# A change to a kernel

A Trainium2 kernel in raw Bass. Each change is traced through the code before it is run; then its result is given, and at the end why.

## The inputs

From the reference program:

~~~python
D_MODEL = 1024
BATCH = 1
SEQ = 256
DEPTH = 2
MEM_LEN = 256
HEAD_DIM = 64
LRU_WIDTH = 256
LRU_BLOCKS = 4
LRU_BLOCK = LRU_WIDTH // LRU_BLOCKS
CONV_WIDTH = 4
LRU_C = 8.0
FOX_HEADS = 8
FOX_WIDTH = FOX_HEADS * HEAD_DIM
RET_HEADS = 4
RET_WIDTH = RET_HEADS * HEAD_DIM
MIX_WIDTH = LRU_WIDTH + FOX_WIDTH + RET_WIDTH
SPLIT_SIZES = (LRU_WIDTH, LRU_WIDTH, FOX_WIDTH, FOX_WIDTH, FOX_WIDTH, FOX_HEADS, RET_WIDTH, RET_WIDTH, RET_WIDTH, RET_WIDTH)
IN_WIDTH = sum(SPLIT_SIZES)
CROSS_HEADS = 4
CROSS_HEAD_DIM = D_MODEL // CROSS_HEADS
D_FF = ((8 * D_MODEL + 3 * 256 - 1) // (3 * 256)) * 256
Q_BLOCK = 128
RET_CHUNK = 128
ROPE_THETA = 10000.0
EPS = 1e-6
NSA_HEADS = 8
NSA_KV_HEADS = 2
CMP_LEN = 32
CMP_STRIDE = 16
CMP_HIDDEN = 256
SLC_LEN = 64
SLC_TOPN = 16
NSA_WINDOW = 512
FORCE_SCORE = 1e4
SB_HEADS = 4
SWA_HEADS = 4
SWA_KV_HEADS = 2
SWA_WINDOW = 128
NUM_BUCKETS = 32
MAX_DISTANCE = 128
N_BIAS_HEADS = NSA_HEADS + SWA_HEADS
D_FF_2 = 2816
NORM_EPS = 1e-6
def setup_inputs(seed=0):
    out = dict(first_inputs(seed))
    for name, value in second_inputs(seed + 1).items():
        if name != "x":
            out[name + "_2"] = value
    return out
def setup_inputs(seed=0):
    import zlib
    import numpy as np
    out = dict(_drawn_inputs(seed))
    spreads = {}
    factors = {'post_mix_g': 2.709,
     'b_rg': 8.0,
     'b_ig': 8.0,
     'pre_cross_g': 3.152,
     'post_cross_g': 2.76,
     'pre_ffn_g': 2.673,
     'post_ffn_g': 3.909,
     'ffn1_norm_2': 8.0,
     'mix_norm_2': 8.0,
     'nsa_q_norm_2': 8.0,
     'nsa_k_norm_2': 8.0,
     'nsa_cmp_k_w1_2': 2.901,
     'nsa_cmp_k_w2_2': 2.865,
     'swa_q_norm_2': 8.0,
     'swa_k_norm_2': 8.0,
     'swa_sinks_2': 42.338,
     'ffn2_norm_2': 8.0}
    for name, (base, spread) in spreads.items():
        noise = np.random.default_rng([zlib.crc32(name.encode()), seed]).standard_normal(out[name].shape)
        drawn = base * np.exp(spread * noise) if base else spread * noise
        out[name] = __import__('jax').numpy.asarray(drawn.astype(out[name].dtype))
    for name, factor in factors.items():
        out[name] = (out[name] * factor).astype(out[name].dtype)
    return out
~~~

## The kernel

This version passes the check below. Parts that the changes do not touch are left out, as marked.

~~~python
from contextlib import ExitStack, contextmanager
import numpy as np
import concourse.bass as bass
from concourse import mybir
F32 = mybir.dt.float32
F32R = mybir.dt.float32r
I32 = mybir.dt.int32
ACT = mybir.ActivationFunctionType
ALU = mybir.AluOpType
AX = mybir.AxisListType
P = 128
D = 1024
KT = D // P
S = 256
ST = S // P
DEPTH = 2
HD = 64
EPS = 1e-6
FF = 2816
FT = FF // P
BIG = -8e30
LOWEST = -3e38
COLS = 256
SLOT = KT * COLS
HK = KT // 2
RING = 4
N_CMP = (S - 32) // 16 + 1
# ... lines 28 to 33 left out
    at, out = 0, {}
# ... lines 35 to 38 left out
SM1, SM1_W = columns(pre_mix=KT, post_mix=KT, pre_cross=KT, post_cross=KT, pre_ffn=KT, post_ffn=KT,
                     conv_w=8, conv_b=2, b_rg=2, b_ig=2, lam=2, fox_b=1, w_rg=256, w_ig=256)
# ... lines 41 to 45 left out
class Counter:
    def __init__(self, loops, name, step=1):
        self.loops, self.name, self.step = loops, name, step
        self.sem = loops.nc.alloc_semaphore(name)
        self.done = 0
        loops.counters.append(self)
    def did(self, instruction):
        instruction.then_inc(self.sem, self.step)
        self.done += self.step
        return self.at(self.done)
    def at(self, value):
        return Mark(self, value, tuple(self.loops.open))
    def now(self):
        return self.at(self.done)
class Mark:
    def __init__(self, counter, value, loops):
        self.counter, self.value, self.loops = counter, value, loops
    def number(self):
        out = self.value
        for loop in self.loops:
# ... lines 66 to 76 left out
    def keep(self, label, mark):
        self.found["keep " + label] = mark.value - self.start[mark.counter.name]
        self.kept[label] = mark.counter
    def last(self, label, counter):
        off = self.known.get("keep " + label, 0)
        return counter.at(self.start[counter.name] + off - self.adds(counter.name))
# ... lines 83 to 87 left out
    def run(self, rounds, engines=mybir.ALL_ENGINES):
        loop = Loop(self.n, self.known)
        self.n += 1
        for c in self.counters:
            loop.start[c.name] = c.done
        for e in self.engines:
            e.passed.clear()
            e.settle()
        with self.nc.Fori(0, rounds, engines=engines) as i:
            loop.i = i
            self.open.append(loop)
            yield loop
            self.open.pop()
        for e in self.engines:
            e.passed.clear()
        for c in self.counters:
            add = c.done - loop.start.get(c.name, 0)
            loop.found[c.name] = add
            c.done = loop.start.get(c.name, 0) + rounds * add
        if self.final:
            assert loop.found == loop.known, f"loop {loop.key} adds otherwise than counted"
        else:
            loop.known.update(loop.found)
class Engine:
    def __init__(self, loops, eng, name):
        self.eng, self.counter, self.passed = eng, Counter(loops, "steps_" + name), {}
        self.settled = loops.nc.alloc_semaphore("settled_" + name)
        loops.engines.append(self)
    def wait(self, *marks):
        for m in marks:
            if m is None:
                continue
            if isinstance(m, (list, tuple)):
                self.wait(*m)
                continue
            key = (m.counter.name, m.loops)
            if m.value <= self.passed.get(key, 0):
                continue
            self.passed[key] = m.value
            self.eng.wait_ge(m.counter.sem, m.number())
    def did(self, instruction):
        return self.counter.did(instruction)
    def settle(self):
        self.eng.sem_inc(self.settled)
    def now(self):
        return self.counter.now()
def build(nc, A, known, final):
    L = Loops(nc, known, final)
    pe, act, dve, pool = (Engine(L, e, n) for e, n in (
        (nc.tensor, "pe"), (nc.scalar, "act"), (nc.vector, "dve"), (nc.gpsimd, "pool")))
    T, AC, V, G = nc.tensor, nc.scalar, nc.vector, nc.gpsimd
    def sb(name, shape, dt=F32):
        return nc.alloc_sbuf_tensor(name, shape, dt)[tuple(slice(None) for _ in shape)]
    def sb_at(name, shape, dt, offset):
        return nc.alloc_sbuf_tensor_at(name, shape, dt, offset=offset)[tuple(slice(None) for _ in shape)]
# ... lines 143 to 145 left out
    proj = sb_at("proj", [P, 13, 2, COLS], F32, base)
    gates = sb_at("gates", [P, 24, S], F32, base + 13 * 2048)
    hid_hi = sb_at("hid_hi", [P, FT, S], F32R, base)
    hid_lo = sb_at("hid_lo", [P, FT, S], F32R, base + FT * 1024)
    lru_at = [base + 13 * 2048 + n * 2048 for n in range(8)]
    xc, lru_r, lru_i, lru_a, lru_t, lru_u, lru_h, lru_g = (
        sb_at(f"lru{n}", [P, 2, S], F32, at) for n, at in enumerate(lru_at))
    mem_hi = sb_at("mem_hi", [P, KT, S], F32R, base + 13 * 2048 + 24 * 1024)
    mem_lo = sb_at("mem_lo", [P, KT, S], F32R, base + 13 * 2048 + 24 * 1024 + 8192)
    table = sb_at("table", [P, 12, S], F32, base + 13 * 2048 + 24 * 1024)
    raw = [sb(f"raw{r}", [P, HK, COLS]) for r in range(RING)]
    w_hi = [sb(f"w_hi{r}", [P, HK, COLS], F32R) for r in range(RING)]
    w_lo = [sb(f"w_lo{r}", [P, HK, COLS], F32R) for r in range(RING)]
    x = sb("x", [P, KT, S])
    xn = sb("xn", [P, KT, S])
    xn_hi, xn_lo = sb("xn_hi", [P, KT, S], F32R), sb("xn_lo", [P, KT, S], F32R)
    y_hi, y_lo = sb("y_hi", [P, KT, S], F32R), sb("y_lo", [P, KT, S], F32R)
    sq = sb("sq", [P, KT, S])
    con = sb("con", [P, CON_W])
    ones = sb("ones", [P, P])
# ... lines 166 to 171 stand in the diff
    stat = sb("stat", [P, 8, 32])
    f8 = act_t[0:8]
    tbl34 = sb("tbl34", [34, 12])
    avg = sb("avg", [P, P])
    eps_t = sb("eps_t", [P, 2])
    kv_c = sb("kv_c", [P, 16 + 2 * HD])
    rows_8 = sb_at("rows_8", [8, 8 * P], F32, base + 45056)
# ... lines 179 to 184 stand in the diff
    acc = [two(bank[i]) for i in range(2, 6)]
    misc = [two(bank[6]), two(bank[7])]
# ... lines 187 to 189 left out
    used = Counter(L, "halves_used")
    hi_done, lo_done = Counter(L, "halves_hi"), Counter(L, "halves_lo")
# ... lines 192 to 197 left out
    with nc.Fori(1, 2 * N_SLOTS // RING, engines=[mybir.EngineType.SP]) as i:
        for r in range(RING):
            nc.sync.wait_ge(lo_done.sem, i * RING + (r - RING + 1))
            load(i * RING + r, r)
    def split():
        for _ in range(2):
            m = hi_done.done
            r = m % RING
            loaded[r].done += 16
            free = used.at(m - RING + 1) if m >= RING else None
            act.wait(loaded[r].now(), free)
            hi = hi_done.did(AC.activation(w_hi[r], raw[r], ACT.Copy))
            dve.wait(hi, free)
            lo_done.did(V.tensor_tensor(w_lo[r], raw[r], w_hi[r].bitcast(F32), ALU.subtract))
    def halves(ahead=True):
# ... lines 213 to 216 left out
        for half in range(2):
            m = used.done
            pe.wait(lo_done.at(m + 1))
            yield half, m % RING
            assert used.done == m + 1
    def products(out, lhs, rhs, first):
        for j, (a, b) in enumerate([(lhs[0], rhs[0]), (lhs[0], rhs[1]), (lhs[1], rhs[0])]):
            m = T.matmul(out, a, b, start=first and j == 0, stop=True, skip_group_check=True)
# ... lines 225 to 232 stand in the diff
                                 [t[:, half * HK + k, :] for t in (hi, lo)], half == 0 and k == 0 and ct == cts[0])
            got = used.did(m)
        return got
    def slot_rows(out, hi, lo, ahead=True):
        for half, r in halves(ahead):
            for rt in range(ST):
                for k in range(HK):
                    m = products(out[:, rt, :], [t[:, half * HK + k, rt * P:(rt + 1) * P] for t in (hi, lo)],
                                 tile(r, k, slice(0, COLS)), half == 0 and k == 0 and rt == 0)
            got = used.did(m)
        return got
# ... lines 244 to 247 left out
    x_in = got_x.did(G.dma_start(x, A["x"]))
    got_mem = Counter(L, "got_mem", 16)
    mem_in = got_mem.did(G.dma_start(xn, A["mem"]))
# ... lines 251 to 266 left out
    for h in range(12):
        pe.wait(vec_out.get(h - 2))
        m = pe.did(T.matmul(bank[h % 2][:, 0:VEC], bcast[:, h, :], onehot, start=True, stop=True))
        dve.wait(m)
# ... lines 271 to 365 stand in the diff
    mem_g = c("mem_g")
# ... lines 367 to 385 stand in the diff
    C3 = float(TWO_PI - C1 - C2)
# ... lines 387 to 393 left out
    for out, quarter in ((sin, 0.0), (cos, 0.25)):
# ... lines 395 to 406 left out
        m = dve.did(V.tensor_scalar(red, red, -float(np.float32(3.1415925)), None, ALU.max))
# ... lines 408 to 413 stand in the diff
    def slot_of(t, n):
        return t[:, bass.ds(n, 1), :, :].rearrange("p o a s -> p (o a) s")
# ... lines 416 to 418 left out
    with L.run(DEPTH) as layer:
        l = layer.i
        sm = lambda name: small[:, SM1[name]]
        pool.wait(pe.now(), act.now(), dve.now())
        small_in = got_small.did(G.dma_start(small[:, 0:SM1_W], A["small1"][bass.ds(l, 1)].rearrange("o p c -> (o p) c")))
# ... lines 424 to 450 stand in the diff
        a = act.did(AC.activation(f8[:, 1, :], f8[:, 1, :], ACT.Ln, bias=one[0:8]))
# ... lines 452 to 454 left out
        m = dve.did(V.tensor_tensor_scan(f8[:, 1, :], ones_row, f8[:, 0, :], 0.0, ALU.mult, ALU.add))
# ... lines 456 to 469 stand in the diff
            w = lambda n: small[:, SM1["conv_w"].start + 2 * n + ct:SM1["conv_w"].start + 2 * n + ct + 1]
# ... lines 471 to 478 left out
        for dst, name in ((misc[0], "w_rg"), (misc[1], "w_ig")):
            for ct in range(2):
                m = T.matmul(dst[:, ct, :], sm(name)[:, ct * P:(ct + 1) * P], xc[:, ct, :], start=True, stop=True)
        gated = pe.did(m)
        act.wait(gated)
        for dst, src, b in ((lru_r, misc[0], "b_rg"), (lru_i, misc[1], "b_ig")):
# ... lines 485 to 499 left out
        for ct in range(2):
# ... lines 501 to 514 left out
        for ct in range(2):
            m = dve.did(V.tensor_tensor_scan(lru_h[:, ct, :], lru_a[:, ct, :], lru_u[:, ct, :], 0.0, ALU.mult, ALU.add))
# ... lines 517 to 522 stand in the diff
            pe.wait(read.get(h - 2))
# ... lines 524 to 529 left out
        def fox_scores(h):
            q, k = proj[head_rows(h), h // 4, (h // 2) % 2, :], proj[head_rows(h), 2 + h // 4, (h // 2) % 2, :]
            out = acc[h % 2].rearrange("p a s -> p (a s)")
            pe.wait(scored.get(h - 2))
# ... lines 534 to 536 left out
        def fox_softmax(h, ready):
# ... lines 538 to 540 left out
            dve.wait(ready, transposed.get(h - 2))
# ... lines 542 to 558 left out
        def causal_transpose(n, lg, dst_bank, dst, ready, free):
            pe.wait(ready, free)
# ... lines 561 to 587 left out
        for n, src in enumerate((rq, rk)):
# ... lines 589 to 593 left out
            dve.wait(act.now())
# ... lines 595 to 599 left out
        read = {}
        for h in range(4):
            q, k = lru_a[head_rows(h), h // 2, :], lru_t[head_rows(h), h // 2, :]
            b = acc[h % 2].rearrange("p a s -> p (a s)")
            pe.wait(read.get(h - 2))
            T.matmul(b[:, 0:S], k[:, 0:P], q[:, :], start=True, stop=True)
            m = pe.did(T.matmul(b[:, S:S + P], k[:, P:S], q[:, P:S], start=True, stop=True))
            dve.wait(m, read.get(("v", h - 2)))
# ... lines 608 to 610 left out
            pe.wait(read[h])
# ... lines 612 to 614 left out
        act.wait(read[("v", 3)])
# ... lines 616 to 628 left out
        m = dve.did(V.tensor_tensor(yr, yr, rinv, ALU.mult))
# ... lines 630 to 644 stand in the diff
            pe.wait(act.now())
        scored, transposed, valued, ysplit, probs, pTs = {}, {}, {}, {}, {}, {}
        for n in range(4 + 2):
            if n < 4:
                h = n
                pe.wait(scored.get(h - 2))
# ... lines 651 to 656 left out
                dve.wait(m, scored.get(h - 2))
# ... lines 658 to 660 left out
                act.wait(m, transposed.get(h - 2))
# ... lines 662 to 672 left out
            if 1 <= n < 5:
                h = n - 1
                pe.wait(probs[h], pTs.get(h - 1))
# ... lines 676 to 680 left out
                act.wait(transposed[h], valued.get(h - 2))
                pTs[h] = act.did(AC.activation(probT[h % 2][:, 0, :], bank[4 + h % 2], ACT.Copy))
            if n >= 2:
                h = n - 2
                pe.wait(pTs[h], ysplit.get(h - 2))
# ... lines 686 to 688 left out
                                     probT[h % 2][:, 0, kt * S:(kt + 1) * S], start=kt == 0, stop=kt == 1)
# ... lines 690 to 699 stand in the diff
    got_table.did(G.dma_start(table[:, 0:11, :], by_row[:, 0:11 * VEC].rearrange("p (h v) -> p h v", v=VEC)[:, :, 0:S]))
    table_in = got_table.did(G.dma_start(table[:, 11, :], by_row[:, 11 * VEC:11 * VEC + S]))
    got_y2 = x_ready
    with L.run(DEPTH) as layer:
        l = layer.i
        sm = lambda name: small[:, SM2[name]]
        pool.wait(pe.now(), act.now(), dve.now())
        small_in = got_small.did(G.dma_start(small[:, 0:SM2_W], A["small2"][bass.ds(l, 1)].rearrange("o p c -> (o p) c")))
# ... lines 708 to 739 stand in the diff
                    a = [t[:, half * HK + k, :] for t in (hi, lo)]
                    products(out[:, 0, :], tile(r, k, slice(0, P)), a, half == 0 and k == 0)
                    for rt in range(ST):
                        mm = products(out[:, 1, rt * P:(rt + 1) * P], [t[:, rt * P:(rt + 1) * P] for t in a],
                                      tile(r, k, slice(P, 2 * P)), False)
                got = used.did(mm)
            return got
        norm_n = [0]
        root_read = [None, None]
        def squares(tiles, ready):
            n, w = norm_n[0], tiles.shape[1]
            norm_n[0] += 1
            dst = sq[:, 2 * (n % 4):2 * (n % 4) + w, :]
            act.wait(ready, squares_read.get(n - 4))
            return n, act.did(AC.activation(dst, tiles, ACT.Square))
        squares_read, roots_read = {}, {}
        def head_norm(tiles, gain, squared):
# ... lines 757 to 759 left out
            pe.wait(m, roots_read.get(n - 2))
# ... lines 761 to 796 left out
        def cmp_hidden(which, part):
            pe.wait(parts[which], parts.get(("hid", 0)))
# ... lines 799 to 810 left out
        def cmp_out(which):
            w2 = small[:, SM2["w2v" if which else "w2k"]].rearrange("p (t d) -> p t d", t=2)
            pe.wait(parts[("hid", which)])
            for g in range(2):
                for t in range(2):
# ... lines 816 to 818 left out
                    else:
                        mm = T.matmul(misc[1][0:N_CMP, 0, g * HD:(g + 1) * HD], h, w2[:, t, :], start=t == 0, stop=t == 1)
# ... lines 821 to 826 left out
        def cmp_k_norm(ready):
# ... lines 828 to 831 left out
            dve.wait(m)
# ... lines 833 to 839 stand in the diff
        head_norm(proj[:, 0, :, :], sm("nsa_q"), s0)
# ... lines 841 to 844 left out
        project(6)
# ... lines 846 to 852 stand in the diff
        cmp_hidden(1, 0)
        project(8, slot_rows)
        head_norm(proj[:, 7, 0:1, :], sm("swa_k"), s4)
# ... lines 856 to 872 stand in the diff
            pe.wait(free[n % 2])
            pending.append((n, slot_T(dense[n % 2], xn_hi, xn_lo)))
# ... lines 875 to 882 stand in the diff
            e.wait(pe.now(), act.now(), dve.now())
        def nsa_scores(h):
# ... lines 885 to 887 left out
            pe.wait(scored.get(h - 1))
            for b in range(2):
                k, out = proj[pr, 2, b, :], bank[2 + b]
                T.matmul(out[:, 0:S], q[:, P:S], k, start=True, stop=True)
                mm = T.matmul(out[:, S:S + P], q[:, 0:P], k[:, 0:P], start=True, stop=True)
# ... lines 893 to 898 left out
        def nsa_exps(h, ready):
            lg = logit[h % 2]
            s6 = stat[:, 0:4, 8 * (h % 2):8 * (h % 2) + 6]
            dve.wait(ready, transposed.get(h - 2))
# ... lines 903 to 914 left out
        def nsa_weights(h, ready):
            lg = logit[h % 2]
            s6 = stat[:, 0:4, 8 * (h % 2):8 * (h % 2) + 6]
            dve.wait(ready, gate_ready)
# ... lines 919 to 969 left out
        scored, transposed, valued, ysplit, pTs, read = {}, {}, {}, {}, {}, {}
# ... lines 971 to 1048 left out
        def sb_sums(h, ready):
            ab = bank[5]
            pe.wait(ready, read.get(("a", h - 1)))
# ... lines 1052 to 1060 left out
            act.wait(m, read.get(("v", h - 2)))
            read[("w", h)] = act.did(AC.activation(probT[1][:, h % 2, 0:384], zt, ACT.Exp))
        def sb_values(h):
            o = bank[7]
            pe.wait(read[("w", h)], read.get(("y", h // 2 - 1)))
# ... lines 1066 to 1069 left out
        for n in range(4 + 2):
# ... lines 1071 to 1081 left out
                sb_sums(n, sp)
            if n >= 2:
# ... lines 1084 to 1089 stand in the diff
        up_banks = [dense[0], dense[1], acc[0]]
        with L.run(2) as loop:
            for half in range(2):
                b = loop.i * 4 + half * 2
                before = loop.last("merged1", dve.counter) if half == 0 else low
                pe.wait(before)
                for part, r in halves():
                    for k in range(HK):
                        n = 0 if part == 0 else 1 + k // 2
                        for ct in range(2):
                            mm = products(up_banks[n][:, ct, :], tile(r, k, slice(ct * P, (ct + 1) * P)),
# ... lines 1101 to 1103 left out
                act.wait(gates_read if half else loop.last("gates_read1", dve.counter))
# ... lines 1105 to 1107 left out
                dve.wait(got, before, sg)
# ... lines 1109 to 1117 left out
                hh = act.did(AC.activation(xn_hi[:, bass.ds(b, 2), :], t3[0], ACT.Copy))
                dve.wait(hh)
                low = dve.did(V.tensor_tensor(xn_lo[:, bass.ds(b, 2), :], t3[0],
                                              xn_hi[:, bass.ds(b, 2), :].bitcast(F32), ALU.subtract))
                if half:
# ... lines 1123 to 1132 stand in the diff
    pool.wait(out_done)
# ... lines 1134 to 1155 left out
    half = HD // 2
# ... lines 1157 to 1169 left out
def lay_out(a):
# ... lines 1171 to 1177 left out
    at = [0]
    def put(block):
        for half in range(2):
# ... lines 1181 to 1185 left out
    def ffn(gate, up, down):
        for c in range(0, FF, COLS):
            put(pair(gate[:, c:c + COLS]))
            put(pair(up[:, c:c + COLS]))
        for j in range(FT // 2):
            put(pair(down[2 * j * P:2 * (j + 1) * P]))
# ... lines 1192 to 1211 left out
        for name, src in (("conv_b", "conv_b"), ("b_rg", "b_rg"), ("b_ig", "b_ig"), ("lam", "lru_lambda")):
# ... lines 1213 to 1221 left out
        (nq, nkc, nvc, nks, nvs, nkw, nvw, ngate, sq, sk, sv, wq, wk, wv, bgate) = np.split(w, np.cumsum(
            [512, 128, 128, 128, 128, 128, 128, 24, 256, 256, 256, 256, 128, 128, 3072])[:-1], axis=1)
# ... lines 1224 to 1240 left out
        up = np.concatenate([a["w_up_nsa_2"][l][by_group8], a["w_up_sb_2"][l], a["w_up_swa_2"][l][by_group4]], 0)
# ... lines 1242 to 1245 left out
        for name, src in (("ffn1", "ffn1_norm_2"), ("mix", "mix_norm_2"), ("ffn2", "ffn2_norm_2")):
            s[:, SM2[name]] = cols(a[src][l])
        for name, src in (("nsa_q", "nsa_q_norm_2"), ("nsa_k", "nsa_k_norm_2"), ("swa_q", "swa_q_norm_2"),
                          ("swa_k", "swa_k_norm_2")):
# ... lines 1250 to 1252 left out
        for name, src in (("w2k", "nsa_cmp_k_w2_2"), ("w2v", "nsa_cmp_v_w2_2")):
# ... lines 1254 to 1258 left out
    bias = np.zeros((34, 12), np.float32)
    bias[0:32] = a["rel_bias_2"]
    bias[32] = BIG / 8
    bias[33, 8:] = BIG / 8
    return {
        "stream": stream, "x": feature_major(a["x"]), "mem": feature_major(a["mem"]),
# ... lines 1265 to 1270 stand in the diff
    for n in ("x", "mem"):
# ... lines 1272 to 1277 stand in the diff
    from concourse.bass_utils import run_bass_kernel_spmd
# ... lines 1279 to 1286 left out
~~~

## The check

Each version is built for the chip and then run in the instruction-level simulator with its race detector on. The run must end, and the outputs must be finite and agree with the reference within bounds. A version can fail by a data race, a semaphore race, a deadlock, NaN or inf, wrong values, a read of memory that it has not written, or a refusal by the build. The simulator fills memory that was never written with NaN and refuses most reads of bytes that still belong to an earlier tile.

## Change 1, to the kernel above

~~~diff
--- before.py
+++ after.py
@@ -166,6 +166,7 @@
     ones_row = sb("ones_row", [8, S])
     small = sb("small", [P, max(SM1_W, SM2_W)])
     root, rinv = sb("root", [P, 2, S]), sb("rinv", [P, 2, S])
+    scale, scale_col = sb("scale", [P, S]), sb("scale_col", [P, 4])
     act_t = sb("act_t", [P, 2, S])
     logit = [sb(f"logit{i}", [P, 2, 512]) for i in range(2)]
     probT = [sb(f"probT{i}", [P, 2, 512]) for i in range(2)]
@@ -179,6 +180,7 @@
     cos, sin = (sb_at(n, [P, S], F32, base + 45056 + 4096 + at) for n, at in (("cos", 0), ("sin", 1024)))
     onehot = sb_at("onehot", [34, VEC], F32, lru_at[3])
     c_late, c_early = xn, sq.rearrange("p a s -> p (a s)")[:, 0:8 * P].rearrange("p (h s) -> p h s", h=8)
+    print("left", nc.sbuf_bytes_remaining)
     bank = [nc.alloc_psum_tensor(f"bank{i}", [P, 512], F32)[:, :] for i in range(8)]
     two = lambda b: b.rearrange("p (a s) -> p a s", a=2)
     dense = [two(bank[0]), two(bank[1])]
@@ -225,8 +227,10 @@
         return m
     def tile(r, k, cols):
         return [t[r][:, k, cols] for t in (w_hi, w_lo)]
-    def slot_T(out, hi, lo, ahead=True, cts=(0, 1)):
+    def slot_T(out, hi, lo, ahead=True, cts=(0, 1), fed=None):
         for half, r in halves(ahead):
+            if fed:
+                pe.wait(fed[2 * half:2 * half + 2])
             for ct in cts:
                 for k in range(HK):
                     m = products(out[:, ct, :], tile(r, k, slice(ct * P, (ct + 1) * P)),
@@ -271,95 +275,159 @@
         vec_out[h] = dve.did(V.tensor_copy(vec_sb[:, h, :], bank[h % 2][:, 0:VEC]))
     pool.wait(vec_out[11])
     skew_out = wrote_vec.did(G.dma_start(A["skew"].rearrange("(p h v) -> p h v", h=12, v=VEC), vec_sb))
-    def mean_square(src_of, n_src, out, after, also=None):
-        sums = None
-        for b in range(n_src):
-            act.wait(after[b])
-            s = act.did(AC.activation(sq[:, 2 * b:2 * b + 2, :], src_of(b), ACT.Square))
-            pe.wait(s)
-            for k in (2 * b, 2 * b + 1):
-                sums = T.matmul(out, avg, sq[:, k, :], start=k == 0, stop=k == KT - 1)
-        return pe.did(sums)
-    def inverse_root(src, w, ready):
-        act.wait(ready)
-        m = act.did(AC.activation(root_f[:, 0:w], src, ACT.Sqrt, bias=eps))
-        dve.wait(m)
-        return dve.did(V.reciprocal(rinv_f[:, 0:w], root_f[:, 0:w]))
     root_f = root.rearrange("p a s -> p (a s)")
     rinv_f = rinv.rearrange("p a s -> p (a s)")
     pool.did(G.memset(eps_t[:, 0:1], EPS))
     eps_set = pool.did(G.memset(eps_t[:, 1:2], 1.0))
     eps, one = eps_t[:, 0:1], eps_t[:, 1:2]
-    def norm_in(src, gain, hi, lo, src_ready, free):
-        ms = mean_square(lambda b: src[:, 2 * b:2 * b + 2, :], 4, misc[0][:, 0, :], [src_ready] * 4)
-        r = inverse_root(misc[0][:, 0, :], S, ms)
-        dve.wait(free, r)
+    scale_2 = scale.unsqueeze(1).broadcast_to([P, 2, S])
+    def pair_of(b):
+        return slice(2 * b, 2 * b + 2)
+    def load_sqrt():
+        act.did(AC.activation(scale_col[:, 2:3], eps, ACT.Sqrt))
+    def sum_squares(src_of, after, adder):
+        for b in range(4):
+            act.wait(after[b])
+            m = act.did(AC.activation(sq[:, pair_of(b), :], src_of(b), ACT.Square))
+            if b:
+                adder.wait(m)
+                m = adder.did(adder.eng.tensor_tensor(sq[:, 0:2, :], sq[:, 0:2, :], sq[:, pair_of(b), :], ALU.add))
+                adder.wait(m)
+        return m
+    def mean_square(summed, out):
+        pe.wait(summed)
+        for k in range(2):
+            m = T.matmul(out, avg, sq[:, k, :], start=k == 0, stop=k == 1)
+        return pe.did(m)
+    def inverse_root(src, w, ready, bias=eps):
+        act.wait(ready)
+        m = act.did(AC.activation(root_f[:, 0:w], src, ACT.Sqrt, bias=bias))
+        dve.wait(m)
+        return dve.did(V.reciprocal(rinv_f[:, 0:w], root_f[:, 0:w]))
+    def norm_in(gain, hi, lo, update, free):
+        load_sqrt()
+        updated, his, marks = [], [], []
         act.wait(free)
-        marks = []
-        for b in range(4):
+        dve.wait(free)
+        for b in range(5):
+            if b < 4:
+                updated.append(update(b))
+                act.wait(updated[b])
+                for k in (2 * b, 2 * b + 1):
+                    m = act.did(AC.activation(hi[:, k, :], x[:, k, :], ACT.Copy, scale=gain[:, k:k + 1]))
+                his.append(m)
+            if b:
+                dve.wait(his[b - 1])
+                for k in (2 * b - 2, 2 * b - 1):
+                    m = dve.did(V.scalar_tensor_tensor(lo[:, k, :], x[:, k, :], gain[:, k:k + 1],
+                                                       hi[:, k, :].bitcast(F32), ALU.mult, ALU.subtract))
+                marks.append(m)
+        return marks, sum_squares(lambda b: x[:, pair_of(b), :], updated, pool)
+    def norm_scale(summed, by_rows=False):
+        m = mean_square(summed, misc[0][:, 0, :])
+        if by_rows:
+            for rt in range(ST):
+                for k in range(2):
+                    mm = T.matmul(misc[1][:, 0, rt:rt + 1], sq[:, k, rt * P:(rt + 1) * P], avg[:, 0:1],
+                                  start=k == 0, stop=k == 1)
+            m = pe.did(mm)
+        act.wait(m)
+        m = act.did(AC.activation(root[:, 0, :], misc[0][:, 0, :], ACT.Sqrt, bias=eps))
+        if by_rows:
+            m = act.did(AC.activation(scale_col[:, 2:4], misc[1][:, 0, 0:2], ACT.Sqrt, bias=eps))
+        dve.wait(m)
+        m = dve.did(V.reciprocal(scale, root[:, 0, :]))
+        if by_rows:
+            m = dve.did(V.reciprocal(scale_col[:, 0:2], scale_col[:, 2:4]))
+        return m
+    def norm_add(gain, ready, scaled=False):
+        load_sqrt()
+        if scaled:
+            m = dve.did(V.scalar_tensor_tensor(root[:, 1, :], root[:, 0, :], EPS, root[:, 0, :], ALU.mult, ALU.mult))
+        ms = mean_square(sum_squares(lambda b: acc[b], ready, dve), misc[0][:, 0, :])
+        if scaled:
+            dve.wait(m, ms)
+            m = dve.did(V.tensor_tensor(root[:, 1, :], misc[0][:, 0, :], root[:, 1, :], ALU.add))
+            r = inverse_root(root[:, 1, :], S, m, 0.0)
+        else:
+            r = inverse_root(misc[0][:, 0, :], S, ms)
+        def update(b):
+            dve.wait(r)
             for k in (2 * b, 2 * b + 1):
-                n = dve.did(V.scalar_tensor_tensor(xn[:, k, :], src[:, k, :], gain[:, k:k + 1], rinv[:, 0, :],
-                                                   ALU.mult, ALU.mult))
-            pair = slice(2 * b, 2 * b + 2)
-            act.wait(n)
-            h = act.did(AC.activation(hi[:, pair, :], xn[:, pair, :], ACT.Copy))
-            dve.wait(h)
-            marks.append(dve.did(V.tensor_tensor(lo[:, pair, :], xn[:, pair, :], hi[:, pair, :].bitcast(F32),
-                                                 ALU.subtract)))
-        return marks[-1]
-    def norm_add(gain, ready):
-        ms = mean_square(lambda b: acc[b], 4, misc[0][:, 0, :], ready)
-        r = inverse_root(misc[0][:, 0, :], S, ms)
-        dve.wait(r)
-        for k in range(KT):
-            n = dve.did(V.scalar_tensor_tensor(sq[:, k, :], acc[k // 2][:, k % 2, :], gain[:, k:k + 1],
-                                               rinv[:, 0, :], ALU.mult, ALU.mult))
-        dve.wait(n)
-        return dve.did(V.tensor_tensor(x, x, sq, ALU.add))
+                n = dve.did(V.scalar_tensor_tensor(sq[:, k, :], acc[b][:, k % 2, :], gain[:, k:k + 1],
+                                                   rinv[:, 0, :], ALU.mult, ALU.mult))
+            dve.wait(n)
+            return dve.did(V.tensor_tensor(x[:, pair_of(b), :], x[:, pair_of(b), :], sq[:, pair_of(b), :], ALU.add))
+        return update
     def split_out(hi, lo, psum, ready):
         act.wait(ready)
         h = act.did(AC.activation(hi, psum, ACT.Copy))
         dve.wait(h)
         return dve.did(V.tensor_tensor(lo, psum, hi.bitcast(F32), ALU.subtract))
-    def ffn(hi, lo, ready, last_ahead):
-        pe.wait(ready)
-        act.wait(pe.now(), dve.now(), act.now())
-        dve.wait(pe.now(), act.now())
-        pe.wait(act.now(), dve.now())
-        with L.run(FF // COLS) as loop:
-            j = loop.i
-            pe.wait(loop.last("silu", act.counter))
-            up_free = loop.last("up", dve.counter)
-            gate = slot_T(dense[0], hi, lo)
-            act.wait(gate, up_free)
-            silu = act.did(AC.activation(act_t, dense[0], ACT.Silu))
-            loop.keep("silu", silu)
-            pe.wait(up_free)
-            up = slot_T(dense[1], hi, lo)
-            dve.wait(up, silu)
+    def ffn(gain, update, last_ahead, free=None):
+        before = [pe.now(), act.now(), dve.now()]
+        fed, summed = norm_in(gain, xn_hi, xn_lo, update, free)
+        act.wait(before)
+        dve.wait(before)
+        pe.wait(before)
+        def gate(fed=None):
+            return slot_T(dense[0], xn_hi, xn_lo, fed=fed)
+        def silu(got):
+            dve.wait(got, dve.now())
+            g = dve.did(V.tensor_tensor(act_t, dense[0], scale_2, ALU.mult))
+            act.wait(g)
+            return g, act.did(AC.activation(act_t, act_t, ACT.Silu))
+        def hidden(j, got, gated):
+            at = bass.ds(j * 2, 2)
+            dve.wait(got, gated)
             h = dve.did(V.tensor_tensor(act_t, act_t, dense[1], ALU.mult))
             act.wait(h)
-            hh = act.did(AC.activation(hid_hi[:, bass.ds(j * 2, 2), :], act_t, ACT.Copy))
+            hh = act.did(AC.activation(hid_hi[:, at, :], act_t, ACT.Copy))
             dve.wait(hh)
-            low = dve.did(V.tensor_tensor(hid_lo[:, bass.ds(j * 2, 2), :], act_t,
-                                          hid_hi[:, bass.ds(j * 2, 2), :].bitcast(F32), ALU.subtract))
-            loop.keep("up", low)
+            dve.did(V.tensor_tensor(hid_lo[:, at, :], act_t, hid_hi[:, at, :].bitcast(F32), ALU.subtract))
+            return h
+        got = gate(fed)
+        dve.wait(norm_scale(summed))
+        read0, gated = silu(got)
+        with L.run(FF // COLS - 1) as loop:
+            pe.wait(loop.last("up read", dve.counter))
+            up = slot_T(dense[1], xn_hi, xn_lo)
+            loop.keep("up read", hidden(loop.i, up, loop.last("gated", act.counter)))
+            pe.wait(loop.last("gate read", dve.counter))
+            read0, gated = silu(gate())
+            loop.keep("gate read", read0)
+            loop.keep("gated", gated)
+        pe.wait(dve.now(), act.now())
+        hidden(FF // COLS - 1, slot_T(dense[1], xn_hi, xn_lo), act.now())
         pe.wait(dve.now(), act.now())
         def down(j, start, ahead=True):
             for k, r in halves(ahead):
                 for ct in range(KT):
-                    w = [t[r].rearrange("p k c -> p (k c)")[:, ct * P:(ct + 1) * P] for t in (w_hi, w_lo)]
-                    h = [t[:, bass.ds(j * 2 + k, 1), :].rearrange("p o s -> p (o s)") for t in (hid_hi, hid_lo)]
-                    m = products(acc[ct // 2][:, ct % 2, :], w, h, start and k == 0 and ct % 2 == 0)
-                got = used.did(m)
-            return got
+                    m = down_tile(j, k, r, ct, start)
+                used.did(m)
+        def down_tile(j, k, r, ct, start=False):
+            w = [t[r].rearrange("p k c -> p (k c)")[:, ct * P:(ct + 1) * P] for t in (w_hi, w_lo)]
+            h = [t[:, bass.ds(j * 2 + k, 1), :].rearrange("p o s -> p (o s)") for t in (hid_hi, hid_lo)]
+            return products(acc[ct // 2][:, ct % 2, :], w, h, start and k == 0 and ct % 2 == 0)
         n = FT // 2
         down(0, True)
         with L.run((n - 3) // 2) as loop:
             down(loop.i * 2 + 1, False)
             down(loop.i * 2 + 2, False)
         down(n - 2, False)
-        return [down(n - 1, False, last_ahead)] * 4
+        if last_ahead:
+            split()
+        m = used.done
+        pe.wait(lo_done.at(m + 2))
+        complete = []
+        for ct in range(KT):
+            for k in range(2):
+                mm = down_tile(n - 1, k, (m + k) % RING, ct)
+                if ct == KT - 1:
+                    used.did(mm)
+            if ct % 2:
+                complete.append(used.now() if ct == KT - 1 else pe.did(mm))
+        return complete
     def out_projection(hi, lo, ready, first_free):
         pe.wait(ready, first_free)
         return [slot_T(acc[b], hi, lo) for b in range(4)]
@@ -367,19 +435,18 @@
     act.wait(mem_in, eps_set, con_in)
     dve.wait(con_in)
     pe.wait(avg_set)
-    ms = mean_square(lambda b: xn[:, 2 * b:2 * b + 2, :], 4, misc[0][:, 0, :], [mem_in] * 4)
+    ms = mean_square(sum_squares(lambda b: xn[:, pair_of(b), :], [mem_in] * 4, dve), misc[0][:, 0, :])
     r = inverse_root(misc[0][:, 0, :], S, ms)
     dve.wait(r, mem_in)
     for b in range(4):
         for k in (2 * b, 2 * b + 1):
             n = dve.did(V.scalar_tensor_tensor(xn[:, k, :], xn[:, k, :], mem_g[:, k:k + 1], rinv[:, 0, :],
                                                ALU.mult, ALU.mult))
-        pair = slice(2 * b, 2 * b + 2)
         act.wait(n)
-        h = act.did(AC.activation(mem_hi[:, pair, :], xn[:, pair, :], ACT.Copy))
+        h = act.did(AC.activation(mem_hi[:, pair_of(b), :], xn[:, pair_of(b), :], ACT.Copy))
         dve.wait(h)
-        mem_ready = dve.did(V.tensor_tensor(mem_lo[:, pair, :], xn[:, pair, :], mem_hi[:, pair, :].bitcast(F32),
-                                            ALU.subtract))
+        mem_ready = dve.did(V.tensor_tensor(mem_lo[:, pair_of(b), :], xn[:, pair_of(b), :],
+                                            mem_hi[:, pair_of(b), :].bitcast(F32), ALU.subtract))
     TWO_PI = 2 * np.pi
     C1 = 6.28125
     C2 = float((np.array([TWO_PI - C1], np.float32).view(np.uint32) & np.uint32(0xfffff000)).view(np.float32)[0])
@@ -408,6 +475,21 @@
         act.wait(m)
         trig = act.did(AC.activation(out, red, ACT.Sin))
         dve.wait(trig)
+    def tap(name, ap, ready):
+        if name in A:
+            pool.wait(ready)
+            t = Counter(L, "tap_" + name, 16)
+            m = t.did(G.dma_start(A[name], ap))
+            for e in (pe, act, dve, pool):
+                e.wait(m)
+    def out_T(dst, r, got):
+        dve.wait(got)
+        return dve.did(V.tensor_tensor(dst, dense[r], scale_2, ALU.mult))
+    def out_rows(dst, r, got):
+        act.wait(got)
+        for rt in range(ST):
+            m = act.did(AC.activation(dst[:, rt, :], dense[r][:, rt, :], ACT.Copy, scale=scale_col[:, rt:rt + 1]))
+        return m
     def causal_values(out, v_of, pT, first=True, last=True):
         T.matmul(out, v_of(0), pT[:, 0:S], start=first, stop=False, skip_group_check=True)
         return T.matmul(out[:, P:S], v_of(1), pT[:, S:S + P], start=False, stop=last, skip_group_check=True)
@@ -424,27 +506,28 @@
         for e in (dve, act, pe):
             e.wait(small_in, pe.now(), act.now(), dve.now(), pool.now())
         split()
-        ready = norm_in(x, sm("pre_mix"), xn_hi, xn_lo, x_in, None)
-        pe.wait(ready)
-        with L.run(4) as loop:
+        free = {0: dve.now(), 1: dve.now()}
+        fed, summed = norm_in(sm("pre_mix"), xn_hi, xn_lo, lambda b: x_in, None)
+        got = [slot_T(dense[0], xn_hi, xn_lo, fed=fed)]
+        dve.wait(norm_scale(summed, True))
+        got.append(slot_T(dense[1], xn_hi, xn_lo))
+        for r in range(2):
+            out_T(proj[:, r, :, :], r, got[r])
+        with L.run(3) as loop:
             for r in range(2):
-                pe.wait(loop.last(f"out{r}", act.counter))
-                got = slot_T(dense[r], xn_hi, xn_lo)
-                act.wait(got)
-                loop.keep(f"out{r}", act.did(AC.activation(slot_of(proj, loop.i * 2 + r), dense[r], ACT.Copy)))
-        pe.wait(act.now())
-        got = slot_T(dense[0], xn_hi, xn_lo)
-        act.wait(got)
-        ly_done = act.did(AC.activation(proj[:, 8, :, :], dense[0], ACT.Copy))
+                pe.wait(loop.last(f"out{r}", dve.counter))
+                loop.keep(f"out{r}", out_T(slot_of(proj, loop.i * 2 + (2 + r)), r, slot_T(dense[r], xn_hi, xn_lo)))
+        pe.wait(dve.now())
+        ly_done = out_T(proj[:, 8, :, :], 0, slot_T(dense[0], xn_hi, xn_lo))
         forget = slot_T(dense[1], xn_hi, xn_lo, cts=(0,))
         pe.wait(ly_done)
-        got = slot_rows(dense[0], xn_hi, xn_lo)
-        act.wait(got)
-        v0_done = act.did(AC.activation(proj[:, 10, :, :], dense[0], ACT.Copy))
+        v0_done = out_rows(proj[:, 10, :, :], 0, slot_rows(dense[0], xn_hi, xn_lo))
         dve.wait(forget)
-        z = dve.did(V.tensor_scalar(f8[:, 0, :], dense[1][0:8, 0, :], small[0:8, SM1["fox_b"]], 0.0, ALU.add, ALU.min))
-        act.wait(forget, z)
-        a = act.did(AC.activation(f8[:, 1, :], dense[1][0:8, 0, :], ACT.Abs, bias=small[0:8, SM1["fox_b"]]))
+        z = dve.did(V.tensor_tensor(f8[:, 0, :], dense[1][0:8, 0, :], scale[0:8, :], ALU.mult))
+        act.wait(z)
+        a = act.did(AC.activation(f8[:, 1, :], f8[:, 0, :], ACT.Abs, bias=small[0:8, SM1["fox_b"]]))
+        dve.wait(z, a)
+        z = dve.did(V.tensor_scalar(f8[:, 0, :], f8[:, 0, :], small[0:8, SM1["fox_b"]], 0.0, ALU.add, ALU.min))
         act.wait(a)
         a = act.did(AC.activation(f8[:, 1, :], f8[:, 1, :], ACT.Exp, scale=-1.0))
         act.wait(a)
@@ -456,14 +539,11 @@
         dve.wait(m)
         c_ready = dve.did(V.tensor_scalar(f8[:, 1, :], f8[:, 1, :], 8.0, None, ALU.mult))
         pe.wait(c_ready)
-        got = slot_rows(dense[1], xn_hi, xn_lo)
-        act.wait(got)
-        v1_done = act.did(AC.activation(proj[:, 11, :, :], dense[1], ACT.Copy))
+        v1_done = out_rows(proj[:, 11, :, :], 1, slot_rows(dense[1], xn_hi, xn_lo))
         pe.wait(v0_done)
-        got = slot_rows(dense[0], xn_hi, xn_lo)
-        act.wait(got)
-        rv_done = act.did(AC.activation(proj[:, 12, :, :], dense[0], ACT.Copy))
+        rv_done = out_rows(proj[:, 12, :, :], 0, slot_rows(dense[0], xn_hi, xn_lo))
         pe.wait(v1_done, rv_done)
+        tap("t_proj", proj[:, 0:9, :, :], rv_done)
         lx, ly = proj[:, 7, :, :], proj[:, 8, :, :]
         dve.wait(ly_done)
         for ct in range(2):
@@ -517,6 +597,7 @@
         dve.wait(m, g)
         m = dve.did(V.tensor_tensor(lru_h, lru_h, lru_g, ALU.mult))
         split_out(y_hi[:, 0:2, :], y_lo[:, 0:2, :], lru_h, m)
+        tap("t_lru", lru_h, m)
         pe.wait(c_ready)
         read = {}
         for h in range(8):
@@ -630,15 +711,23 @@
         dve.wait(m, sg)
         m = dve.did(V.tensor_tensor(yr, yr, lru_g, ALU.mult))
         ret_done = split_out(y_hi[:, 6:8, :], y_lo[:, 6:8, :], yr, m)
+        tap("t_y", y_hi.bitcast(F32), ret_done)
         got = out_projection(y_hi, y_lo, ret_done, None)
-        x_ready = norm_add(sm("post_mix"), got)
-        ready = norm_in(x, sm("pre_cross"), xn_hi, xn_lo, x_ready, None)
-        pe.wait(ready, mem_ready)
-        for form, first, hi, lo in ((slot_T, 0, xn_hi, xn_lo), (slot_T, 4, mem_hi, mem_lo), (slot_rows, 8, mem_hi, mem_lo)):
+        update = norm_add(sm("post_mix"), got)
+        fed, summed = norm_in(sm("pre_cross"), xn_hi, xn_lo, update, None)
+        for n in range(4):
+            pe.wait(free.get(n))
+            got = slot_T(dense[n % 2], xn_hi, xn_lo, fed=fed if n == 0 else None)
+            if n == 0:
+                dve.wait(norm_scale(summed))
+            free[n + 2] = out_T(proj[:, n, :, :], n % 2, got)
+        pe.wait(free[4], free[5], mem_ready)
+        act.wait(free[5])
+        for form, first in ((slot_T, 4), (slot_rows, 8)):
             with L.run(2) as loop:
                 for r in range(2):
                     pe.wait(loop.last(f"out{r}", act.counter))
-                    got = form(dense[r], hi, lo)
+                    got = form(dense[r], mem_hi, mem_lo)
                     act.wait(got)
                     loop.keep(f"out{r}", act.did(AC.activation(slot_of(proj, loop.i * 2 + (r + first)),
                                                                dense[r], ACT.Copy)))
@@ -690,10 +779,11 @@
                 valued[h] = pe.did(m)
                 ysplit[h] = split_out(y_hi[:, 2 * h:2 * h + 2, :], y_lo[:, 2 * h:2 * h + 2, :], misc[h % 2], valued[h])
         got = out_projection(y_hi, y_lo, ysplit[3], None)
-        x_ready = norm_add(sm("post_cross"), got)
-        ready = norm_in(x, sm("pre_ffn"), xn_hi, xn_lo, x_ready, None)
-        got = ffn(xn_hi, xn_lo, ready, False)
-        x_ready = norm_add(sm("post_ffn"), got)
+        got = ffn(sm("pre_ffn"), norm_add(sm("post_cross"), got), False)
+        update = norm_add(sm("post_ffn"), got, True)
+        for b in range(4):
+            x_ready = update(b)
+        tap("t_x3", x, x_ready)
     got_table = Counter(L, "got_table", 16)
     pool.wait(skew_out, pe.now())
     by_row = A["skew"][P - 1:P - 1 + P * (12 * VEC - 1)].rearrange("(p v) -> p v", v=12 * VEC - 1)
@@ -708,32 +798,30 @@
         for e in (dve, act, pe):
             e.wait(small_in, pe.now(), act.now(), dve.now(), pool.now(), table_in)
         split()
-        def half_ffn(gain, x_ready, last_ahead):
-            ready = norm_in(x, gain, xn_hi, xn_lo, x_ready, None)
-            got = ffn(xn_hi, xn_lo, ready, last_ahead)
-            dve.wait(got)
-            for b in range(4):
-                m = dve.did(V.scalar_tensor_tensor(x[:, 2 * b:2 * b + 2, :], acc[b], 0.5, x[:, 2 * b:2 * b + 2, :],
-                                                   ALU.mult, ALU.add))
-            return m
-        x_ready = half_ffn(sm("ffn1"), None, True)
-        ready = norm_in(x, sm("mix"), xn_hi, xn_lo, x_ready, pe.now())
-        pe.wait(ready, act.now(), dve.now())
-        act.wait(pe.now(), dve.now())
-        with L.run(2) as loop:
-            for r in range(2):
-                pe.wait(loop.last(f"out{r}", act.counter))
-                got = slot_T(dense[r], xn_hi, xn_lo)
-                act.wait(got)
-                loop.keep(f"out{r}", act.did(AC.activation(slot_of(proj, loop.i * 2 + r), dense[r], ACT.Copy)))
-        free = {0: act.now(), 1: act.now()}
-        slots_out = {}
+        wg = sm("w_gate").rearrange("p (k n) -> p k n", k=KT)
+        wg_ready = dve.did(V.tensor_tensor(wg, wg, sm("mix").unsqueeze(2).broadcast_to([P, KT, 24]), ALU.mult))
+        def half_ffn(gain, update, last_ahead, free=None):
+            got = ffn(gain, update, last_ahead, free)
+            def add(b):
+                dve.wait(got[b])
+                m = dve.did(V.scalar_tensor_tensor(sq[:, pair_of(b), :], acc[b], 0.5, scale_2, ALU.mult, ALU.mult))
+                dve.wait(m)
+                return dve.did(V.tensor_tensor(x[:, pair_of(b), :], x[:, pair_of(b), :], sq[:, pair_of(b), :], ALU.add))
+            return add
+        update = half_ffn(sm("ffn1"), lambda b: None, True)
+        fed, summed = norm_in(sm("mix"), xn_hi, xn_lo, update, pe.now())
+        free, slots_out = {0: None, 1: None}, {}
         def project(slot, form=slot_T):
             r = slot % 2
             pe.wait(free[r])
-            got = form(dense[r], xn_hi, xn_lo)
-            act.wait(got)
-            slots_out[slot] = free[r] = act.did(AC.activation(proj[:, slot, :, :], dense[r], ACT.Copy))
+            out = out_T if form is slot_T else out_rows
+            slots_out[slot] = free[r] = out(proj[:, slot, :, :], r, form(dense[r], xn_hi, xn_lo))
+        got = slot_T(dense[0], xn_hi, xn_lo, fed=fed)
+        act.wait(got)
+        dve.wait(norm_scale(summed, True), got)
+        slots_out[0] = free[0] = out_T(proj[:, 0, :, :], 0, got)
+        for n in range(1, 4):
+            project(n)
         def swa_kv(out, hi, lo):
             for half, r in halves():
                 for k in range(HK):
@@ -833,7 +921,7 @@
             m = dve.did(V.reciprocal(k_root, k_root))
             dve.wait(m)
             return dve.did(V.scalar_tensor_tensor(kc, kc, sm("nsa_k"), k_root, ALU.mult, ALU.mult))
-        m = act.now()
+        m = slots_out[3]
         cmp_blocks(0, m)
         s0, s1, s2 = (squares(proj[:, n, :, :], m) for n in range(3))
         project(4)
@@ -846,7 +934,15 @@
         head_norm(proj[:, 2, :, :], sm("nsa_k"), s2)
         cmp_hidden(0, 1)
         s3 = squares(proj[:, 6, :, :], slots_out[6])
-        project(7, swa_kv)
+        pe.wait(free[1])
+        got = swa_kv(dense[1], xn_hi, xn_lo)
+        dve.wait(got)
+        k7 = dve.did(V.tensor_tensor(proj[:, 7, 0, :], dense[1][:, 0, :], scale, ALU.mult))
+        act.wait(got, k7)
+        for rt in range(ST):
+            m = act.did(AC.activation(proj[:, 7, 1, rt * P:(rt + 1) * P], dense[1][:, 1, rt * P:(rt + 1) * P], ACT.Copy,
+                                      scale=scale_col[:, rt:rt + 1]))
+        slots_out[7] = free[1] = m
         s4 = squares(proj[:, 7, 0:1, :], slots_out[7])
         head_norm(proj[:, 6, :, :], sm("swa_q"), s3)
         k_in = cmp_out(0)
@@ -856,17 +952,19 @@
         cmp_k_norm(k_in)
         cmp_hidden(1, 1)
         gate24 = stat[:, 4:6, 0:24]
-        wg = sm("w_gate").rearrange("p (k n) -> p k n", k=KT)
+        pe.wait(wg_ready)
         pe.wait(roots_read[4])
         for rt in range(2):
             for k in range(KT):
-                mm = T.matmul(bank[4][:, rt * 24:(rt + 1) * 24], xn[:, k, rt * P:(rt + 1) * P], wg[:, k, :],
+                mm = T.matmul(bank[4][:, rt * 24:(rt + 1) * 24], x[:, k, rt * P:(rt + 1) * P], wg[:, k, :],
                               start=k == 0, stop=k == KT - 1)
         gate_in = pe.did(mm)
         project(9, slot_rows)
         cmp_out(1)
         act.wait(gate_in)
-        gate_ready = act.did(AC.activation(gate24, bank[4][:, 0:48].rearrange("p (r n) -> p r n", r=2), ACT.Sigmoid))
+        for rt in range(ST):
+            gate_ready = act.did(AC.activation(gate24[:, rt, :], bank[4][:, rt * 24:(rt + 1) * 24], ACT.Sigmoid,
+                                               scale=scale_col[:, rt:rt + 1]))
         pending = []
         def gate_slot(n):
             read_gate_slot()
@@ -875,8 +973,7 @@
         def read_gate_slot():
             if pending:
                 n, got = pending.pop()
-                act.wait(got)
-                free[n % 2] = act.did(AC.activation(gates[:, 2 * n:2 * n + 2, :], dense[n % 2], ACT.Copy))
+                free[n % 2] = out_T(gates[:, 2 * n:2 * n + 2, :], n % 2, got)
         CL, CE = slice(384, 384 + N_CMP), slice(384 + N_CMP, 384 + N_CMP + N_CMP0)
         scored, transposed, valued, ysplit, pTs = {}, {}, {}, {}, {}
         for e in (pe, act, dve):
@@ -1084,6 +1181,7 @@
                 swa_values(n - 2)
         read_gate_slot()
         sb_done = [ysplit[3], read[("y", 1)]]
+        tap("u_y", y_hi.bitcast(F32), sb_done)
         pe.wait(sb_done, act.now(), dve.now())
         for e in (act, dve):
             e.wait(pe.now(), act.now(), dve.now())
@@ -1123,10 +1221,12 @@
                     loop.keep("merged1", low)
                     loop.keep("gates_read1", gates_read)
         got = out_projection(xn_hi, xn_lo, [dve.now(), act.now()], None)
+        def add(b):
+            dve.wait(got[b])
+            return dve.did(V.tensor_tensor(x[:, pair_of(b), :], x[:, pair_of(b), :], acc[b], ALU.add))
+        update = half_ffn(sm("ffn2"), add, False, got[3])
         for b in range(4):
-            dve.wait(got[b])
-            m = dve.did(V.tensor_tensor(x[:, 2 * b:2 * b + 2, :], x[:, 2 * b:2 * b + 2, :], acc[b], ALU.add))
-        x_ready = half_ffn(sm("ffn2"), m, False)
+            update(b)
     pool.wait(dve.now())
     stored = Counter(L, "stored", 16)
     out_done = stored.did(G.dma_start(A["out"], x))
@@ -1265,6 +1365,7 @@
         "positions": np.ascontiguousarray(np.broadcast_to(a["positions"].reshape(1, S), (P, S))),
         "rel_bias": bias, "con": con, "early": early, "small1": small1, "small2": small2,
     }
+TAPS = {}
 def program(nc, arrays, known, final):
     A = {n: nc.dram_tensor("in_" + n, a.shape, mybir.dt.from_np(a.dtype), kind="ExternalInput").ap()
          for n, a in arrays.items()}
@@ -1272,6 +1373,8 @@
         A[n] = A[n].rearrange("p (k s) -> p k s", k=KT)
     A["out"] = nc.dram_tensor("out", (P, KT, S), F32, kind="ExternalOutput").ap()
     A["skew"] = nc.dram_tensor("skew", (P * 12 * VEC,), F32, kind="Internal").ap()
+    for n, shape in TAPS.items():
+        A[n] = nc.dram_tensor(n, shape, F32, kind="ExternalOutput").ap()
     build(nc, A, known, final)
 def kernel(**inputs):
     import concourse.bacc as bacc
~~~

### Trace

1. Hunks in order.
   - `scale` [P,256] and `scale_col` [P,4] are new, 1040 bytes per partition; a `print` is added.
   - `slot_T` gains `fed`.
   - Norms, `ffn` and `down` are rewritten: `sq`, `root`, `rinv`, `act_t`, banks 0 to 7, `used`, and steps of PE, ACT, DVE and Pool.
   - The memory norm adds on DVE. `tap`, `out_T`, `out_rows` are new.
   - First layers: `proj` 0 to 8 is written by DVE and 10 to 12 by ACT. The forget path (`f8`) is reordered. Cross queries are unrolled.
   - Second layers: `half_ffn` is scaled, `wg` absorbs the gain, and slots, gates and slot 7 are rescaled.
   - `TAPS` is empty, so every `tap` does nothing.

2. Algebra. `hi` and `lo` now hold x·gain without the token factor.
   - Gate is multiplied by `scale_2` before Silu; up is not. So `acc` lacks one factor of scale.
   - `half_ffn` restores it with `0.5, scale_2`.
   - `norm_add(..., True)` needs acc/sqrt(mean(acc²)+EPS/scale²), and 1/scale² is root². `root[:, 1, :]` receives EPS·root², the mean is added, and Sqrt runs with bias 0.0. `root[:, 0, :]` is unchanged since `norm_scale`.
   - The gates use x·(wg·gain), then Sigmoid with the row scale. The values are right.

3. Does `fed` release a half too early? `marks` gets four entries, one per pair of k. Half 0 reads k 0 to 3 and waits on marks 0 and 1; half 1 waits on 2 and 3. Each low part follows `dve.wait(his[b - 1])`, so both parts are covered.

4. `sq` has three writers.
   - In `norm_in`, DVE uses pair b as a temporary, then adds into x. ACT squares pair b only after `updated[b]`.
   - Pool adds after `adder.wait(m)` and waits on its own add each time.
   - PE reads pairs after `pe.wait(summed)`. The next writer of `sq` waits on later PE or DVE work: `ready[b]` from PE in `norm_add`, `slots_out[3]` in `squares`. Closed.
   - The Pool add has only SBUF operands, so the ban on PSUM for that engine does not bite.

5. `ffn` loop, 10 rounds, slot order gate0, up0, gate1 ... gate10, up10. This matches `put(gate)`, `put(up)` for 11 columns.
   - Per round ACT counts 2 (hid_hi copy, Silu). `gated` sits at 2, so its `last` on round 0 is the start value: the Silu before the loop.
   - Per round DVE counts 3 (product, low, gate read). `gate read` at 3 gives the start value, which is the g before the loop. `up read` at 1 gives start−2 on round 0, harmless since `pe.wait(before)` covers dense[1]; on round 1 it gives start+1, the product of round 0.
   - A middle round and round 9 repeat this; up10 follows `pe.wait(dve.now(), act.now())`.
   - Four halves per round keep `m % RING` constant.

6. `act_t` in that loop: g waits on `dve.now()`, which includes the low part, and that waited on the hid_hi copy. Silu in place waits on g; the product waits on `gated`. Closed.

7. Last down slot: `m = used.done`, ring slots m and m+1, outer ct, inner k.
   - `used.did` is called for k = 0 and 1 at ct 7 only, so the slots are released after every read. Two increments match two halves.
   - `complete` has four marks, one per bank 2 to 5. DVE or ACT reads bank 2 while PE writes bank 3, so no bank is shared.
   - All these matmuls have start False, so no bits are cleared.

8. `norm_scale` by rows writes columns 0 and 1 of bank 7. The second column's start clears the bits of the first. The Trainium skill's PSUM page says only bits are cleared, not data, and the first column's sum is finished. `scale_col[:, 2:3]` is a scratch for `load_sqrt`; ACT has waited on later DVE work before each such write.

9. Who orders ACT's reads of `scale_col[:, 0:2]`? `out_rows` waits only on PE. For slot 10, PE passed `pe.wait(ly_done)`, a DVE step after the reciprocal; for slot 8 of the second half, PE passed `free[0]`, also DVE. Slot 7 waits on `k7`. The gate Sigmoid follows PE work that has passed such marks. Ordered.

10. First-layer loop of 3: two DVE steps per round, `out0` at 1 gives start−1, which is the r=0 `out_T`; `out1` gives start. Both are exactly the right previous readers. Slots run 2 to 7, then 8.

11. Forget path. Old: z was written, then `act.wait(forget, z)`, so any DVE wait on the later Ln also covered z. New: Abs, then `dve.wait(z, a)` and z rewritten in `f8[:, 0, :]`, while Exp waits only on Abs. Does the later reader of `f8[:, 0, :]` wait on the new z?
    - The scan reads `f8[:, 0, :]`, and the lines between Ln and scan (452 to 454) are left out. If they wait only on Ln, the second z is followed by a DVE read with no semaphore, and the Trainium skill's VectorE page says DRAIN does not make that safe.
    - If z is named there, it is closed. The printed lines do not decide; it stays the main open risk.

12. Cross queries: `free[0]` and `free[1]` are old marks, but the first query matmul also waits on `fed`, after PE passed `rv_done`, `v1_done` and `ret_done`. `free[4]` and `free[5]` order the last two query reads before the memory loop, so dense[0] and dense[1] are free and `proj` 0 to 3 is visible to PE.

13. Second layers: `xn_hi` is rewritten by the ffn2 norm while `out_projection` reads it; `free=got[3]` holds both ACT and DVE. At mix, `proj` overlays `hid`; `out_T` waits on `got`, behind every down matmul on PE. `x` is read by the gate matmuls in place of `xn`, and x changes only after the later projection. `wg` is changed in place on DVE, and `pe.wait(wg_ready)` stands before the read.
    - Head norms rewrite `root` after squares that wait on `slots_out[3]`, hence after the reciprocal.

14. Legality: each DVE operation has at most one PSUM input (`dense[r]` with `scale_2`, `acc[b]` with `scale_2` or `rinv`). ACT takes [P,1] scales. The 1040-byte growth cannot be totalled, since `con` and parts of `small` are unseen.

15. Weighing. No printed line yields a fault. The riskiest new access that closes is the rewrite of `xn_hi` before ffn2, closed by `half_ffn(sm("ffn2"), add, False, got[3])`. The unresolved one is the second z in step 11: if unclosed it would be a data race on `f8[:, 0, :]`. Forecast: the version passes, with that doubt held open.

Verdict before the run: it passes the check (chance of passing: 60 in 100).

### Result

The version passed the check.

## Why change 1 passed

A near version failed with a data race:

~~~text
RaceCondition: Single-core race (core 0)
WRITE(xn_hi) without proper synchronization with prior op READ(xn_hi) which is PE instruction #10067, but this WRITE is only synchronized with PE instructions through #10052.
Prior Instruction I-10553 :  PE Matmult out=[dt.float32@bank5_set+256:[[512, 128], [1, 256]]] in=[dt.float32r@xn_hi_set:[[2048, 128], [1, 256]], dt.float32r@w_lo0_set+128:[[1024, 128], [1, 128]]] start_tensor_calc=False stop_tensor_calc=True tile_size=(128, 128) tile_position=(0, 0) 
[cut]
~~~

From that version to this one:

~~~diff
--- before.py
+++ after.py
@@ -365,7 +365,7 @@
         dve.wait(h)
         return dve.did(V.tensor_tensor(lo, psum, hi.bitcast(F32), ALU.subtract))
-    def ffn(gain, update, last_ahead):
+    def ffn(gain, update, last_ahead, free=None):
         before = [pe.now(), act.now(), dve.now()]
-        fed, summed = norm_in(gain, xn_hi, xn_lo, update, pe.now())
+        fed, summed = norm_in(gain, xn_hi, xn_lo, update, free)
         act.wait(before)
         dve.wait(before)
@@ -801,6 +801,6 @@
         wg = sm("w_gate").rearrange("p (k n) -> p k n", k=KT)
         wg_ready = dve.did(V.tensor_tensor(wg, wg, sm("mix").unsqueeze(2).broadcast_to([P, KT, 24]), ALU.mult))
-        def half_ffn(gain, update, last_ahead):
-            got = ffn(gain, update, last_ahead)
+        def half_ffn(gain, update, last_ahead, free=None):
+            got = ffn(gain, update, last_ahead, free)
             def add(b):
                 dve.wait(got[b])
@@ -1225,5 +1225,5 @@
             dve.wait(got[b])
             return dve.did(V.tensor_tensor(x[:, pair_of(b), :], x[:, pair_of(b), :], acc[b], ALU.add))
-        update = half_ffn(sm("ffn2"), add, False)
+        update = half_ffn(sm("ffn2"), add, False, got[3])
         for b in range(4):
             update(b)
~~~

The change lets ACT rewrite `xn_hi` for the ffn2 norm while `out_projection(xn_hi, xn_lo, ...)` may still read it. `add(b)` waits only on `got[b]`, so the write for pair 0 is ordered after `acc[0]`, while every later slot still reads all of `xn_hi`. `half_ffn(sm("ffn2"), add, False, got[3])` reaches `act.wait(free)` and `dve.wait(free)` and closes this.

The near version passed `pe.now()`, which looks like "all PE work so far". By the code it is the `steps_pe` counter, but `slot_T` increments `used`. The slot reads are therefore absent from that mark; `got[3]` is a `used` mark.

The message fits. Its read, into bank5 at +256 with `w_lo0` at +128 and `xn_hi` at its start, is the last slot's half 0, `ct` 1, `k` 0, third product. That is matmul 12 + 3 = 15 of the slot, and 10067 − 10052 = 15. So ACT was synchronized just to the end of the `acc[2]` slot, likely through the split-ahead wait `used.at(m - RING + 1)`; the body of `halves` is left out.

The deciding rule here is that a wait covers PE's matmuls only up to the increment it counts.

On a chip. No chip run of this version is shown, and a pass in the simulator leaves that open.

The trace in hindsight. The forecast was right. Step 13 decided it: it named the ffn2 rewrite of `xn_hi` and `free=got[3]` on ACT and DVE. It did not say why `pe.now()` would fail there, namely that `slot_T` counts on `used`.

The recounts agree: 1024 + 16 = 1040 bytes; 10 rounds; 2 ACT and 3 DVE steps per round, with marks at start, start and start−2; slots 2 to 7.

Step 11 rested on left-out lines 452 to 454 and stayed open. The clean run settles it for the detector: whatever those lines hold, the reads of `f8[:, 0, :]` after the second z are ordered there. Step 14 left space open; the build fitted.

To carry over. When a norm writes operand tiles pair by pair while a projection that reads them may still run, check that its "free" mark counts an increment on the last of those matmuls or on a later one: here `pe.now()` does not, since `slot_T` increments `used`.
